# A change to a kernel

A Trainium2 kernel in Tile for eight cores. Each change is traced through the code before it is run; then its result is given, and at the end why.

## The inputs

From the reference program:

~~~python
D_MODEL = 1024
BATCH = 1
SEQ = 512
DEPTH = 1
SSD_HEADS = 16
SSD_HEAD_DIM = 64
SSD_INNER = SSD_HEADS * SSD_HEAD_DIM
SSD_GROUPS = 2
SSD_STATE = 128
SSD_CONV_DIM = SSD_INNER + 2 * SSD_GROUPS * SSD_STATE
CONV_WIDTH = 4
SSD_CHUNK = 128
ATT_HEADS = 8
ATT_KV_HEADS = 2
ATT_HEAD_DIM = 64
ATT_WIDTH = ATT_HEADS * ATT_HEAD_DIM
IDX_HEADS = 4
IDX_HEAD_DIM = 64
TOPK_MAX = 256
Q_BLOCK = 128
POOL_WINDOWS = (2, 4, 8, 16)
POOL_GROUPS = 4
POOL_GROUP_DIM = 128
POOL_WIDTH = POOL_GROUPS * POOL_GROUP_DIM
N_BRANCH = 3
FFN_HIDDEN = ((8 * D_MODEL // 3 + 255) // 256) * 256
EPS = 1e-6
IN_SIZES = (SSD_INNER, SSD_CONV_DIM, SSD_HEADS, ATT_WIDTH, ATT_KV_HEADS * ATT_HEAD_DIM, ATT_KV_HEADS * ATT_HEAD_DIM, IDX_HEADS * IDX_HEAD_DIM, IDX_HEAD_DIM, IDX_HEADS, POOL_WIDTH, N_BRANCH * D_MODEL)
kernel_name = "hybrid_ssd_dsa_pool_gated_block"
_first_inputs = setup_float32
_narrow_inputs = setup_float32
~~~

The reference program's inputs, by name, type and shape, before any split over the cores:

~~~text
x: bfloat16 [1, 512, 1024]
norm1_w: bfloat16 [1, 1024]
w_in: bfloat16 [1, 1024, 7252]
conv_w: bfloat16 [1, 4, 1536]
conv_b: bfloat16 [1, 1536]
dt_bias: bfloat16 [1, 16]
a_log: bfloat16 [1, 16]
d_skip: bfloat16 [1, 16]
ssd_norm_w: bfloat16 [1, 1024]
pool_w: bfloat16 [1, 4, 128, 128]
pool_scale: bfloat16 [1, 512]
w_up_ssd: bfloat16 [1, 1024, 1024]
w_up_attn: bfloat16 [1, 512, 1024]
w_up_pool: bfloat16 [1, 512, 1024]
w_out: bfloat16 [1, 1024, 1024]
norm2_w: bfloat16 [1, 1024]
w_ffn_in: bfloat16 [1, 1024, 5632]
w_ffn_out: bfloat16 [1, 2816, 1024]
final_norm_w: bfloat16 [1024]
~~~

## The kernel

This version passes the check below. Parts that the changes do not touch are left out, as marked.

~~~python
import concourse.bass as bass
import concourse.tile as tile
from concourse import mybir
F32 = mybir.dt.float32
BF = mybir.dt.bfloat16
ALU = mybir.AluOpType
ACTF = mybir.ActivationFunctionType
AX = mybir.AxisListType
ET = mybir.EngineType
D = 1024
T = 512
EPS = 1e-6
NEG = -1e30
Z0, X0, B0, C0, DT0, Q0, K0, V0, QI0, KI0, WI0, U0, G0 = (
    0, 1024, 2048, 2304, 2560, 2576, 3088, 3216, 3344, 3600, 3664, 3668, 4180)
FH = 2816
FS = FH // 8
MT = ((0, 128), (128, 128), (256, 96))
NB = 10
SEGO = (0, 512, 896, 1152)
def input_shard_spec():
    return {}
def kernel(tc, ins, outs):
# ... lines 24 to 28 left out
    mm = nc.tensor.matmul
    vec_, act_, pool_ = nc.vector, nc.scalar, nc.gpsimd
# ... lines 31 to 37 left out
    ):
        def bank(name, dt=F32, n=512):
            return ps.tile([128, n], dt, name=name, tag="mm")
        def v8(p):
            return p[:].rearrange("p (m q) -> p m q", m=8)
        rG = act.tile([128, 8, 3, 64], BF, name="rG")
        rP = act.tile([128, 8, 64], BF, name="rP")
        rA2 = act.tile([128, 8, 64], BF, name="rA2")
        rE1 = act.tile([128, 3, 8, 64], BF, name="rE1")
        rE2 = act.tile([128, 2, 8, 64], BF, name="rE2")
        rQ = act.tile([128, 8, 64], BF, name="rQ")
        with tc.collective(replica_groups=groups, shared_outs=[rG[:], rP[:], rA2[:], rE1[:], rE2[:], rQ[:]], sems=7) as cc:
            sG, sP, sA2, sE1, sKV, sE2, sQ = cc.sems
            def r128(v):
                return v.rearrange("(k p) -> k p", p=128)
            def wsl(c0, n):
                return w_in[:, bass.ds(c0, n)].rearrange("(k p) n -> p k n", p=128)
            chain = []
            def ld(o, i, after=None):
                d = nc.sync.dma_start(out=o, in_=i)
                prev = after if after is not None else (chain[-4] if len(chain) >= 4 else None)
                if prev is not None:
                    tc.add_manual_dep(d.ins, prev.ins.name, mybir.DependencyInfo(mybir.DependencyClass.Sync, mybir.DependencyReason.DATA),
                                      reason="queue depth")
                chain.append(d)
            def wld(name, c0, n, parts=2, after=None):
                t = wts.tile([128, 8, n], BF, name=name)
                src = wsl(c0, n)
                q = 8 // parts
                for i in range(parts):
                    ld(t[:, q * i:q * i + q, :], src[:, q * i:q * i + q, :], after)
                return t
            wqi = wts.tile([128, 8, 324], BF, name="wqi")
            act_.dma_start(out=wqi[:], in_=wsl(QI0, 324))
            w1r = cst.tile([8, 128], BF, name="w1r")
# ... lines 73 to 76 left out
            x0 = act.tile([67, D], BF, name="x0")
            nc.sync.dma_start(out=x0[3:67, :], in_=x[bass.ds(pid_sp * 64, 64), :])
            nc.sync.dma_start(out=x0[0:3, :], in_=x[bass.ds((pid_sp + 7) % 8 * 64 + 61, 3), :])
            xx = act.tile([128, 4, D], BF, name="xx")
            for n in range(4):
                nc.sync.dma_start(out=xx[:, n, :], in_=x[128 * n:128 * n + 128, :])
            rows = cst.tile([26, 128], BF, name="rows")
# ... lines 84 to 88 left out
            wBC = wts.tile([128, 8, 512], BF, name="wBC")
# ... lines 90 to 96 left out
            zrow = cst.tile([128, T], BF, name="zrow")
            vec_.memset(zrow[:], 0.0)
            epsc = cst.tile([128, 1], F32, name="epsc")
            vec_.memset(epsc[:], EPS)
            oneb = cst.tile([128, 128], BF, name="oneb")
            vec_.memset(oneb[:], 1.0)
            def warm(n):
                p = pt.tile([128, T], F32, name="warm", tag="tr")
                for _ in range(n):
                    mm(p[:], lhsT=oneb[:], rhs=zrow[:], start=True, stop=True)
            one_f = cst.tile([128, 128], F32, name="one_f")
            pool_.memset(one_f[:], 1.0)
            idf = cst.tile([128, 128], F32, name="idf")
            pool_.affine_select(out=idf[:], in_=one_f[:], compare_op=ALU.is_equal, fill=0.0, base=0,
                                pattern=[[-1, 128]], channel_multiplier=1)
            idb = cst.tile([128, 128], BF, name="idb")
            pool_.tensor_copy(out=idb[:], in_=idf[:])
            tb = cst.tile([128, 2], F32, name="tb")
            act_.activation(out=tb[:, 0:1], in_=epsc[:], func=ACTF.Sqrt)
            ftab = cst.tile([67, 8], F32, name="ftab")
            pool_.memset(ftab[:], 1.0)
            pool_.memset(ftab[0:3, 0:1], 0.0)
            flag = cst.tile([67, 1], F32, name="flag")
            pool_.tensor_copy(out=flag[:], in_=ftab[:, bass.ds(pid_g, 1)])
            dup = cst.tile([128, 128], BF, name="dup")
# ... lines 122 to 125 left out
            h2 = cst.tile([128, 6], BF, name="h2")
            for i, nm in enumerate(("dt_bias", "a_log", "d_skip")):
                pool_.dma_start(out=h2[:, 2 * i:2 * i + 2], in_=ins[nm][:, bass.ds(pid_g * 2, 2)].to_broadcast([128, 2]))
            qibd = act.tile([128, 2, 128], BF, name="qibd")
            pool_.memset(qibd[:], 0.0)
            band = cst.tile([64, 960], BF, name="band")
            pool_.memset(band[:], 0.0)
            pool_.affine_select(out=band[:], in_=band[:], compare_op=ALU.is_ge, fill=NEG, base=448,
                                pattern=[[-1, 960]], channel_multiplier=1)
            cmr = cst.tile([64, 512], BF, name="cmr")
            pool_.tensor_copy(out=cmr[:], in_=band[:, bass.ds(448 - pid_g * 64, 512)])
            which = cst.tile([1, 128], F32, name="which")
            pool_.iota(which[:].rearrange("p (b c l) -> p b c l", b=4, c=2), pattern=[[0, 4], [1, 2], [0, 16]], base=1, channel_multiplier=0,
                       allow_small_or_imprecise_dtypes=True)
            pows = cst.tile([128, NB], F32, name="pows")
            for i in range(NB):
                vec_.memset(pows[:, i:i + 1], 1.0625 * 3.0 ** -(i + 1))
            warm(8)
            vps = pt.tile([128, 64], BF, name="vps", tag="tr")
            nc.tensor.transpose(vps[:, 0:8], w1r[:, :], idb[:8, :8])
            w1 = cst.tile([128, 8], F32, name="w1")
            vec_.tensor_copy(out=w1[:], in_=vps[:, 0:8])
            warm(2)
            ssq = act.tile([128, 5, 2], F32, name="ssq")
            rms = act.tile([128, 5], F32, name="rms")
            rstd = act.tile([128, 5], F32, name="rstd")
            def sq_act(src, n, c):
                jk = act.tile([128, D], BF, name="jk", tag="segd", bufs=2)
                act_.activation(out=jk[:src.shape[0], :src.shape[1]], in_=src, func=ACTF.Square, accum_out=ssq[:src.shape[0], n, c:c + 1])
            def sq_vec(src, n, c):
                jk = act.tile([128, D], BF, name="jk", tag="segd", bufs=2)
                return vec_.scalar_tensor_tensor(out=jk[:src.shape[0], :src.shape[1]], in0=src, scalar=1.0, in1=src,
                                          op0=ALU.mult, op1=ALU.mult, accum_out=ssq[:src.shape[0], n, c:c + 1])
# ... lines 159 to 165 left out
            x0n = act.tile([67, D], BF, name="x0n", tag="L", bufs=2)
            vec_.tensor_scalar(out=x0n[:], in0=x0[:], scalar1=rstd[:67, 4:5], scalar2=flag[:], op0=ALU.mult, op1=ALU.mult)
            xwp = pt.tile([128, 8, 68], BF, name="xwp", tag="tr")
            for k in range(8):
                nc.tensor.transpose(xwp[:, k, 0:67], x0n[:, k * 128:(k + 1) * 128], idb[:67, :67])
            xw = act.tile([128, 8, 68], BF, name="xw")
# ... lines 172 to 174 left out
            xo = xw[:, :, 3:67]
            def rst(a):
                sl = slice(2 * a, 2 * a + 2)
                act_.activation(out=rms[:, sl], in_=ssq[:, sl, 0], func=ACTF.Sqrt, scale=1.0 / D, bias=epsc[:])
            def scale(a):
                sl = slice(2 * a, 2 * a + 2)
                vec_.reciprocal(out=rstd[:, sl], in_=rms[:, sl])
                for n in (2 * a, 2 * a + 1):
                    vec_.tensor_scalar(out=xx[:, n, :], in0=xx[:, n, :], scalar1=rstd[:, n:n + 1], scalar2=None, op0=ALU.mult)
            rst(0)
            sq_act(xx[:, 2, :], 2, 0)
            sE1t = act.tile([128, 3, 64], BF, name="sE1t")
# ... lines 187 to 201 left out
            wi = act.tile([128, 2], F32, name="wi")
# ... lines 203 to 205 left out
            wkv = wts.tile([128, 8, 386], BF, name="wkv")
# ... lines 207 to 213 left out
            pw = wts.tile([128, 128], BF, name="pw")
            nc.sync.dma_start(out=pw[:], in_=ins["pool_w"][0].rearrange("g c d -> (g c) d")[bass.ds(ug * 128, 128), :])
            wg = wld("wg", pid_sp * 384 + G0, 384, 4)
            rows2 = cst.tile([24, 128], BF, name="rows2")
            for i, nm in enumerate((ins["norm2_w"][0], ins["final_norm_w"], ins["ssd_norm_w"][0])):
                nc.sync.dma_start(out=rows2[8 * i:8 * i + 8, :], in_=r128(nm))
            wpa = wts.tile([128, 8, D], BF, name="wpa")
# ... lines 221 to 227 left out
            def wfull(name, src):
                t = wts.tile([128, 8, D], BF, name=name)
                for q in range(8):
                    ld(t[:, q, :], src[128 * q:128 * q + 128, :])
                return t
            wus = wfull("wus", ins["w_up_ssd"][0])
            wo = wfull("wo", ins["w_out"][0])
            wfi = wts.tile([128, 8, 2, FS], BF, name="wfi")
            wfo = wts.tile([128, 3, D], BF, name="wfo")
            def ldfi(q, after=None):
                for ab in (1, 0):
                    ld(wfi[:, 4 * q:4 * q + 4, ab, :],
                       ins["w_ffn_in"][0][512 * q:512 * q + 512, bass.ds(pid_sp * FS + ab * FH, FS)].rearrange("(k p) n -> p k n", p=128), after)
            def ldfo():
                for i, (o, n) in enumerate(MT):
                    ld(wfo[:n, i, :], ins["w_ffn_out"][0][bass.ds(pid_sp * FS + o, n), :])
# ... lines 244 to 248 left out
            cmp_ = pt.tile([128, T], F32, name="cmp", tag="tr")
            mm(cmp_[:], lhsT=dup[0:64, :], rhs=cmr[:], start=True, stop=True)
            etp = pt.tile([128, 128], BF, name="etp", tag="tr")
            nc.tensor.transpose(etp[:], dup[:], idb[:])
            cmask = cst.tile([128, 512], BF, name="cmask")
            act_.copy(out=cmask[:], in_=cmp_[:])
            et = cst.tile([128, 128], BF, name="et")
            act_.mul(out=et[:], in_=etp[:], mul=0.5)
            xT = act.tile([128, 8, T], BF, name="xT", tag="R8")
            xtp = [ps.tile([128, 2, T], BF, name="xtp", tag="mm") for _ in range(4)]
# ... lines 259 to 262 left out
            wcp = pt.tile([128, 64], F32, name="wcp", tag="tr")
            mm(wcp[:, 0:1], lhsT=which[0:1, :], rhs=one_f[0:1, 0:1], start=True, stop=True)
            wcol = cst.tile([128, 1], F32, name="wcol")
            act_.copy(out=wcol[:], in_=wcp[:, 0:1])
            vps2 = pt.tile([128, 64], BF, name="vps2", tag="tr")
            nc.tensor.transpose(vps2[:, 0:26], rows[:, :], idb[:26, :26])
            vec = cst.tile([128, 26], F32, name="vec")
# ... lines 270 to 274 left out
            for i in range(2):
                sp = bank("sp")
                mm(sp[:], lhsT=qibd[:, i, :], rhs=kiT, start=True, stop=True)
                r = act.tile([128, T], BF, name=f"relu{i}")
                vec_.tensor_scalar(out=r[:], in0=sp[:], scalar1=0.0, scalar2=wi[:, i:i + 1], op0=ALU.max, op1=ALU.mult)
                rs.append(r)
            diag = act.tile([128, 20, 128], BF, name="diag")
# ... lines 282 to 285 left out
            for b in range(4):
# ... lines 287 to 289 left out
                for k in (2 * b, 2 * b + 1):
                    if b % 2:
                        act_.activation(out=xT[:, k, :], in_=xtp[b][:, k % 2, :], func=ACTF.Copy, scale=w1[:, k:k + 1])
                    else:
                        vec_.tensor_scalar(out=xT[:, k, :], in0=xtp[b][:, k % 2, :], scalar1=w1[:, k:k + 1], scalar2=None, op0=ALU.mult)
            def proj(w, name, n=128):
                p = bank(name)
                for k in range(8):
                    mm(p[:n, :], lhsT=w(k), rhs=xT[:, k, :], start=(k == 0), stop=(k == 7))
                return p
            sE2t = act.tile([128, 8, 2, 64], BF, name="sE2t")
            def bc(t):
                p = bank("bc")
                for k in range(8):
                    mm(p[:, 0:67], lhsT=wBC[:, k, 128 * t:128 * t + 128], rhs=xw[:, k, 0:67], start=(k == 0), stop=(k == 7))
                bp = act.tile([128, 67], BF, name=f"bp{t}")
                act_.copy(out=bp[:], in_=p[:, 0:67])
                return bp
            def bconv(t, bp):
                p = bank("bcv")
                for j in range(4):
                    mm(p[:, 0:64], lhsT=diag[:, 4 + 4 * t + j, :], rhs=bp[:, j:j + 64], start=(j == 0), stop=(j == 3))
                gsl = slice(4 * (t % 2), 4 * (t % 2) + 4)
                act_.activation(out=sE2t[:, gsl, t // 2, :], in_=p[:, 0:64].unsqueeze(1).to_broadcast([128, 4, 64]), func=ACTF.Silu,
                                bias=vec[:, 21 + t:22 + t])
# ... lines 315 to 318 left out
            score = act.tile([128, T], F32, name="score")
# ... lines 320 to 325 left out
            amask = act.tile([128, T], BF, name="amask")
            def search():
                mnx = act.tile([128, 4], F32, name="mnx")
# ... lines 329 to 332 left out
                stp = act.tile([128, NB], F32, name="stp")
                off = act.tile([128, NB], F32, name="off")
                vec_.tensor_scalar(out=stp[:], in0=pows[:], scalar1=mnx[:, 2:3], scalar2=None, op0=ALU.mult)
                vec_.tensor_scalar(out=off[:], in0=stp[:], scalar1=wcol[:], scalar2=None, op0=ALU.mult)
                lo = act.tile([128, NB + 1], F32, name="lo")
                up = act.tile([128, NB + 1], F32, name="up")
                own = act.tile([128, NB + 1], F32, name="own")
                md = act.tile([128, NB + 1], F32, name="md")
                cnt = act.tile([128, NB], F32, name="cnt")
                oth = act.tile([128, NB], F32, name="oth")
# ... lines 343 to 346 left out
                ge = act.tile([128, T], BF, name="ge")
                for i in range(NB):
# ... lines 349 to 355 left out
                    vec_.scalar_tensor_tensor(out=own[:, i + 1:i + 2], in0=cnt[:, i:i + 1], scalar=127.5, in1=stp[:, i:i + 1], op0=ALU.is_ge, op1=ALU.mult)
                    vec_.scalar_tensor_tensor(out=up[:, i + 1:i + 2], in0=oth[:, i:i + 1], scalar=127.5, in1=stp[:, i:i + 1], op0=ALU.is_ge, op1=ALU.mult)
                    if i < NB - 1:
                        vec_.scalar_tensor_tensor(out=md[:, i + 1:i + 2], in0=lo[:, i:i + 1], scalar=own[:, i + 1:i + 2],
                                                  in1=off[:, i + 1:i + 2], op0=ALU.add, op1=ALU.add)
                    yield
                vec_.scalar_tensor_tensor(out=lo[:, NB:NB + 1], in0=lo[:, NB - 1:NB], scalar=up[:, NB:NB + 1], in1=own[:, NB:NB + 1],
                                          op0=ALU.add, op1=ALU.add)
                vec_.tensor_scalar(out=amask[:], in0=score[:], scalar1=lo[:, NB:NB + 1], scalar2=NEG, op0=ALU.is_lt, op1=ALU.mult)
            se = search()
            def tick(n):
                for _ in range(2 * n):
                    next(se, None)
            pad = act.tile([128, T + 3], BF, name="pad")
            pool_.memset(pad[:, 0:3], 0.0)
            p = proj(lambda k: wx[:, k, :], "xbc")
            act_.copy(out=pad[:, 3:], in_=p[:])
            e2 = bank("e2")
            for t in range(2):
                for k in range(8):
                    mm(e2[:, 64 * t:64 * t + 64], lhsT=wkv[:, k, 128 * t:128 * t + 128], rhs=xo[:, k, :], start=(k == 0), stop=(k == 7))
            act_.copy(out=sE1t[:, 1:3, :], in_=e2[:, 0:128].rearrange("p (t q) -> p t q", t=2))
            for t in (1, 2):
                cc.remote_dma_broadcast_einops(rE1[:, t], sE1t[:, t], remote_sem=sKV, repeat="R P F -> S P R F")
            tick(1)
            p = bank("cv")
            for j in range(4):
                mm(p[:], lhsT=diag[:, j, :], rhs=pad[:, j:j + T], start=(j == 0), stop=(j == 3))
            xs = act.tile([128, T], BF, name="xs")
            act_.activation(out=xs[:], in_=p[:], func=ACTF.Silu, bias=vec[:, 20:21])
            act_.activation(out=tb[:, 1:2], in_=epsc[:], func=ACTF.Softplus)
            tick(1)
            tri = cst.tile([128, 512], BF, name="tri")
            pool_.memset(tri[:], 1.0)
            pool_.affine_select(out=tri[:], in_=tri[:], compare_op=ALU.is_ge, fill=0.0, base=0,
                                pattern=[[1, 512]], channel_multiplier=-1)
            neg = cst.tile([128, 128], F32, name="neg")
            pool_.memset(neg[:], 0.0)
            pool_.affine_select(out=neg[:], in_=neg[:], compare_op=ALU.is_ge, fill=NEG, base=0,
                                pattern=[[1, 128]], channel_multiplier=-1)
            xdt = act.tile([128, 2, 4, 128], BF, name="xdt")
            pool_.memset(xdt[:], 0.0)
            qbd = act.tile([128, 4, 128], BF, name="qbd")
            pool_.memset(qbd[:], 0.0)
            dcol = act.tile([128, 1], F32, name="dcol")
            pool_.tensor_copy(out=dcol[0:64, :], in_=h2[0:64, 4:5])
            pool_.tensor_copy(out=dcol[64:128, :], in_=h2[64:128, 5:6])
            wins = cst.tile([128, 4], F32, name="wins")
            for i in range(4):
                pool_.memset(wins[:, i:i + 1], float(2 << i))
            win = cst.tile([128, 1], F32, name="win")
            pool_.tensor_copy(out=win[:], in_=wins[:, bass.ds(pid_g // 2, 1)])
            dif = cst.tile([128, 144], F32, name="dif")
            pool_.iota(dif[:], pattern=[[1, 144]], base=0, channel_multiplier=-1, allow_small_or_imprecise_dtypes=True)
            inw = cst.tile([128, 144], F32, name="inw")
            pool_.tensor_scalar(out=inw[:], in0=dif[:], scalar1=win[:], scalar2=None, op0=ALU.is_lt)
            pool_.affine_select(out=inw[:], in_=inw[:], compare_op=ALU.is_ge, fill=0.0, base=0,
                                pattern=[[1, 144]], channel_multiplier=-1)
            cnts = cst.tile([128, 2], F32, name="cnts")
            pool_.iota(cnts[:, 0:1], pattern=[[0, 1]], base=1, channel_multiplier=1, allow_small_or_imprecise_dtypes=True)
            pool_.tensor_scalar(out=cnts[:, 0:1], in0=cnts[:, 0:1], scalar1=win[:], scalar2=None, op0=ALU.min)
            pool_.tensor_copy(out=cnts[:, 1:2], in_=win[:])
            pbd = cst.tile([128, 2, 144], BF, name="pbd")
            dcn = cst.tile([128, 128], F32, name="dcn")
            for i in range(2):
                pool_.tensor_copy(out=pbd[:, i, 128:144], in_=inw[:, 128:144])
                pool_.tensor_scalar(out=dcn[:], in0=idf[:], scalar1=cnts[:, i:i + 1], scalar2=None, op0=ALU.mult)
                pool_.tensor_tensor(out=pbd[:, i, 0:128], in0=inw[:, 0:128], in1=dcn[:], op=ALU.subtract)
            ict = cst.tile([128, 17], F32, name="ict")
            pool_.iota(ict[:, 0:16], pattern=[[1, 16]], base=1, channel_multiplier=0, allow_small_or_imprecise_dtypes=True)
            pool_.tensor_scalar(out=ict[:, 0:16], in0=ict[:, 0:16], scalar1=win[:], scalar2=None, op0=ALU.min)
            pool_.tensor_copy(out=ict[:, 16:17], in_=win[:])
            us = act.tile([128, 4, 128], BF, name="us")
            dtx = act.tile([128, 4, 2], F32, name="dtx")
            for c in range(4):
                vp = bank("vp")
                for k in range(8):
                    mm(vp[:, 0:130], lhsT=xT[:, k, c * 128:(c + 1) * 128], rhs=wkv[:, k, 256:386], start=(k == 0), stop=(k == 7))
                act_.copy(out=us[:, c, :], in_=vp[:, 2:130])
                vec_.tensor_tensor(out=dtx[:, c, :], in0=vp[:, 0:2], in1=h2[:, 0:2], op=ALU.add)
                if c == 0:
                    tick(1)
            dt = act.tile([128, 4, 2], F32, name="dt")
            act_.activation(out=dt[:], in_=dtx[:], func=ACTF.Softplus)
            tp = pt.tile([128, T], BF, name="tpx", tag="tr")
            for c in range(4):
                nc.tensor.transpose(tp[:, c * 128:(c + 1) * 128], xs[:, c * 128:(c + 1) * 128], idb[:])
            tpv = tp[:].rearrange("p (c j d) -> p c j d", c=4, j=2)
            for j in range(2):
                vec_.tensor_tensor(out=xdt[:, j, :, 64 * j:64 * j + 64], in0=tpv[:, :, j, :],
                                   in1=dt[:, :, j:j + 1].to_broadcast([128, 4, 64]), op=ALU.mult)
            cc.wait_inc(sE2, 32, acquire=[rE2[:]])
            BT, CT = [rE2[:, t].rearrange("p r f -> p (r f)") for t in range(2)]
            cbt = act.tile([128, 1280], BF, name="cbt")
            for b in range(4):
                n = T - 128 * b
                p = pt.tile([128, T], F32, name="cbp", tag="tr")
                mm(p[:, :n], lhsT=BT[:, b * 128:(b + 1) * 128], rhs=CT[:, b * 128:], start=True, stop=True)
                act_.copy(out=cbt[:, SEGO[b]:SEGO[b] + n], in_=p[:, :n])
            acp = bank("acp")
            ea = act.tile([128, 2], F32, name="ea")
            act_.activation(out=ea[:], in_=h2[:, 2:4], func=ACTF.Exp)
            ah = act.tile([128, 4, 2], BF, name="ah")
            vec_.scalar_tensor_tensor(out=ah[:], in0=dt[:], scalar=-1.0, in1=ea[:].unsqueeze(1).to_broadcast([128, 4, 2]), op0=ALU.mult, op1=ALU.mult)
            acv = acp[:, 0:8].rearrange("p (c j) -> p c j", c=4)
            mm(acv, lhsT=tri[:, 0:128], rhs=ah[:], start=True, stop=False)
            for c in range(3):
                mm(acv[:, c + 1:4, :], lhsT=oneb[:], rhs=ah[:, c:c + 1, :].to_broadcast([128, 3 - c, 2]), start=False, stop=(c == 2))
            nacs = act.tile([128, 4, 2], F32, name="nacs")
            vec_.tensor_scalar(out=nacs[:], in0=acv, scalar1=-1.0, scalar2=None, op0=ALU.mult)
            abs_, segs, Ls = [], [], []
            for j in range(2):
                ab = bank("ab")
                for c in range(4):
                    mm(ab[:, 128 * c:], lhsT=ah[:, c, j:j + 1].to_broadcast([128, 128]), rhs=tri[:, :T - 128 * c], start=(c == 0), stop=(c == 3))
                segd = act.tile([128, 4, 128], F32, name="segd", tag="segd", bufs=2)
                vec_.tensor_tensor(out=segd[:], in0=ab[:].rearrange("p (b l) -> p b l", b=4),
                                   in1=neg[:].unsqueeze(1).to_broadcast([128, 4, 128]), op=ALU.add)
                abs_.append(ab)
                segs.append(segd)
            zp = proj(lambda k: wz[:, k, :], "zp")
            def decay(j):
                ab, segd = abs_[j], segs[j]
                L = act.tile([128, 1280], BF, name="L", tag="L", bufs=2)
                for b in range(4):
                    o, n = SEGO[b], T - 128 * b
                    if b < 3:
                        act_.activation(out=L[:, o + 128:o + n], in_=ab[:, 128 * b + 128:], func=ACTF.Exp, bias=nacs[:, b, j:j + 1])
                    act_.activation(out=L[:, o:o + 128], in_=segd[:, b, :], func=ACTF.Exp, bias=nacs[:, b, j:j + 1])
                Ls.append(L)
            decay(0)
            th = act.tile([128, T], BF, name="th")
            act_.activation(out=th[:], in_=zp[:], func=ACTF.Tanh, scale=0.5)
            tick(2)
            sz = act.tile([128, T], BF, name="sz")
            vec_.scalar_tensor_tensor(out=sz[:], in0=th[:], scalar=1.0, in1=zp[:], op0=ALU.add, op1=ALU.mult)
            decay(1)
            sQt = act.tile([128, 8, 64], BF, name="sQt")
            qp = proj(lambda k: wq[:, k, :], "qp", 64)
            qv = qp[0:64, :].rearrange("p (s f) -> p s f", s=8)
            act_.mul(out=sQt[0:64], in_=qv, mul=0.125)
            act_.mul(out=sQt[64:128], in_=qv, mul=0.125)
            cc.remote_dma_broadcast_einops(rQ[:], sQt[:], remote_sem=sQ, rearrange="R P S F -> S P R F")
            icr = cst.tile([128, 17], F32, name="icr")
            vec_.reciprocal(out=icr[:], in_=ict[:])
            pp = bank("pp")
            for c in range(4):
                mm(pp[:, 128 * c:128 * c + 128], lhsT=us[:, c, :], rhs=pbd[:, min(c, 1), 0:128], start=(c == 0), stop=False)
            for c in range(3):
                mm(pp[:, 128 * c + 128:128 * c + 144], lhsT=us[:, c, :], rhs=pbd[:, 1, 128:144], start=False, stop=(c == 2))
            plb = act.tile([128, T], BF, name="plb")
            act_.activation(out=plb[:, 16:], in_=pp[:, 16:], func=ACTF.Copy, scale=icr[:, 16:17])
            sGt = act.tile([128, 8, 3, 64], BF, name="sGt")
            def gate(b):
                p = proj(lambda k: wg[:, k, 128 * b:128 * b + 128], "gp")
                act_.activation(out=sGt[:, :, b, :], in_=p[:].rearrange("p (s f) -> p s f", s=8), func=ACTF.Tanh, scale=0.5)
            yp = bank("yp")
            gate(0)
            for j in range(2):
                tick(1)
                vec_.tensor_tensor(out=Ls[j][:], in0=Ls[j][:], in1=cbt[:], op=ALU.mult)
                for b in range(4):
                    o, n = SEGO[b], T - 128 * b
                    mm(yp[:, 128 * b:], lhsT=xdt[:, j, b, :], rhs=Ls[j][:, o:o + n], start=(j == 0 and b == 0), stop=(j == 1 and b == 3))
                if j == 0:
                    gate(1)
                    vec_.tensor_tensor(out=plb[:, 0:16], in0=pp[:, 0:16], in1=icr[:, 0:16], op=ALU.mult)
            sPt = act.tile([128, 8, 64], BF, name="sPt")
            mp = bank("mp")
            mm(mp[:], lhsT=pw[:], rhs=plb[:], start=True, stop=True)
            act_.activation(out=sPt[:], in_=mp[:].rearrange("p (s f) -> p s f", s=8), func=ACTF.Copy, scale=vec[:, 25:26])
            cc.remote_dma_broadcast_einops(rP[:], sPt[:], remote_sem=sP, rearrange="R P S F -> S P R F")
            gate(2)
            cc.remote_dma_broadcast_einops(rG[:].rearrange("p r t f -> p r (t f)"), sGt[:].rearrange("p r t f -> p r (t f)"),
                                           remote_sem=sG, rearrange="R P S F -> S P R F")
            cc.wait_inc(sKV, 32, acquire=[rE1[:, 1:3]])
            vtp = pt.tile([128, T], BF, name="vtp", tag="tr")
            for c in range(4):
                nc.tensor.transpose(vtp[:, c * 128:(c + 1) * 128], rE1[:, 2, 2 * c:2 * c + 2].rearrange("p r f -> p (r f)"), idb[:])
            v2 = act.tile([128, 4, 128], BF, name="v2")
            act_.copy(out=v2[:], in_=vtp[:].rearrange("p (c d) -> p c d", c=4))
            kT = rE1[:, 1].rearrange("p r f -> p (r f)")
            cc.wait_inc(sQ, 16, acquire=[rQ[:]])
            for a in range(2):
                pool_.tensor_copy(out=qbd[64 * a:64 * a + 64, :, 64 * a:64 * a + 64], in_=rQ[64 * a:64 * a + 64, 4 * a:4 * a + 4, :])
            for _ in se:
                pass
            y1 = act.tile([128, T], F32, name="y1")
            vec_.scalar_tensor_tensor(out=y1[:], in0=xs[:], scalar=dcol[:], in1=yp[:], op0=ALU.mult, op1=ALU.add)
            sA2t = act.tile([128, 8, 64], BF, name="sA2t")
            vec_.scalar_tensor_tensor(out=sA2t[:].rearrange("p s f -> p (s f)"), in0=y1[:], scalar=0.5, in1=sz[:], op0=ALU.mult, op1=ALU.mult)
            cc.remote_dma_broadcast_einops(rA2[:], sA2t[:], remote_sem=sA2, rearrange="R P S F -> S P R F")
            vps3 = pt.tile([128, 64], BF, name="vps3", tag="tr")
            nc.tensor.transpose(vps3[:, 0:24], rows2[:, :], idb[:24, :24])
            vec2 = cst.tile([128, 24], F32, name="vec2")
            act_.copy(out=vec2[:], in_=vps3[:, 0:24])
            xop = pt.tile([128, 8, 68], BF, name="xop", tag="tr")
            for k in range(8):
                nc.tensor.transpose(xop[:, k, 0:67], x0[:, k * 128:(k + 1) * 128], idb[:67, :67])
            xoT = act.tile([128, 8, 64], BF, name="xoT")
            act_.copy(out=xoT[:], in_=xop[:, :, 3:67])
            w2h = act.tile([128, 8], F32, name="w2h")
            xw2 = act.tile([128, 8, 64], F32, name="xw2")
# ... lines 559 to 561 left out
            att = act.tile([128, 8, T], BF, name="att", tag="xx")
# ... lines 563 to 570 left out
            for i in range(4):
                mx = act.tile([128, 4], F32, name=f"mx{i}")
# ... lines 573 to 577 left out
            def prob(i):
                vec_.reciprocal(out=mxs[i][:, 2:3], in_=mxs[i][:, 1:2])
                pn = act.tile([128, T], BF, name=f"pn{i}", tag="pn", bufs=2)
                vec_.tensor_scalar(out=pn[:], in0=prs[i], scalar1=mxs[i][:, 2:3], scalar2=None, op0=ALU.mult)
                tp = pt.tile([128, T], BF, name="tpp", tag="tr")
                for c in range(4):
                    nc.tensor.transpose(tp[:, c * 128:(c + 1) * 128], pn[:, c * 128:(c + 1) * 128], idb[:])
                return tp[:].rearrange("p (c q) -> p c q", c=4)
            ya = act.tile([128, 4, 64], BF, name="ya")
            ops = []
            def pv(i):
                op = bank("op")
                for c in range(4):
                    mm(op[:, 0:128], lhsT=v2[:, c, :], rhs=pT[:, c, i, :], start=(c == 0), stop=(c == 3))
                ops.append(op)
            def yae(i):
                vec_.tensor_copy(out=ya[0:64, i, :], in_=ops[i][0:64, 0:64])
                act_.copy(out=ya[64:128, i, :], in_=ops[i][64:128, 64:128])
            def bq(r):
                return r[:].unsqueeze(1).to_broadcast([128, 8, 64])
            def bm(c0):
                return vec2[:, c0:c0 + 8].unsqueeze(2).to_broadcast([128, 8, 64])
            cc.wait_inc(sP, 16, acquire=[rP[:]])
# ... lines 601 to 625 left out
            yw = act.tile([128, 8, 64], BF, name="yw")
            nsq = act.tile([128, 8, 64], BF, name="nsq", tag="sq")
# ... lines 628 to 636 left out
            nya = act.tile([128, 64], F32, name="nya")
# ... lines 638 to 644 left out
            m1 = act.tile([128, 8, 64], F32, name="m1")
            m2 = act.tile([128, 8, 64], F32, name="m2", tag="segd", bufs=2)
            m3 = act.tile([128, 8, 64], F32, name="m3")
            g0 = act.tile([128, 8, 64], F32, name="g0", tag="score")
            mg = act.tile([128, 8, 64], BF, name="mg")
            vec_.scalar_tensor_tensor(out=m1[:], in0=gv[:, 16:24], scalar=1.0, in1=v8(u1), op0=ALU.add, op1=ALU.mult)
            vec_.scalar_tensor_tensor(out=m2[:], in0=gv[:, 8:16], scalar=1.0, in1=v8(u2), op0=ALU.add, op1=ALU.mult)
            ry = act.tile([128, 64], F32, name="ry")
# ... lines 653 to 660 left out
            hT = act.tile([128, 8, 64], F32, name="hT")
            hw = act.tile([128, 8, 64], BF, name="hw")
        rHt = wts.tile([128, 2, 8, 4, 64], BF, name="rHt", tag="wBC")
        rH = [rHt[:, q] for q in range(2)]
        rR = act.tile([128, 8, 64], F32, name="rR", tag="y1")
        rC = [wts.tile([128, 8, 4, 64], BF, name=f"rC{i}", tag=("wg", "wkv")[i]) for i in range(2)]
        rOb = wts.tile([128, 8, 1024], BF, name="rOb", tag="wpa")
        rO = [rOb[0:64, 4 * q:4 * q + 4].rearrange("p a (b c) -> p (a b) c", b=2) for q in range(2)]
        with tc.collective(replica_groups=groups, shared_outs=[rH[0], rH[1], rR[:], rC[0][:], rC[1][:], rO[0], rO[1]], sems=7) as cc:
# ... lines 670 to 688 left out
            n2q = act.tile([128, 8, 64], BF, name="n2q", tag="sq")
# ... lines 690 to 696 left out
            n2a = act.tile([128, 64], F32, name="n2a")
            act_.activation(out=n2a[:], in_=n2p[:, 0:64], func=ACTF.Sqrt, scale=1.0 / D, bias=epsc[:])
            r2 = act.tile([128, 64], F32, name="r2")
# ... lines 700 to 714 left out
            for i, (o, n) in enumerate(MT):
                bns.append(act.tile([128, T], BF, name=f"bn{i}", tag=f"bn{i}"))
                ans.append(act.tile([128, T], F32, name="an", tag="segd", bufs=2))
                sls.append(act.tile([128, T], BF, name=f"sl{i}", tag="pn", bufs=2))
                acts.append(act.tile([128, T], BF, name=f"ac{i}", tag=f"relu{i}" if i < 2 else "ge"))
            def evac(i):
                o, n = MT[i]
                vec_.tensor_tensor(out=bns[i][:n, :], in0=fb[2 * i + 1][:n, :], in1=rRf[:n, :], op=ALU.mult)
                vec_.tensor_tensor(out=ans[i][:n, :], in0=fb[2 * i][:n, :], in1=rRf[:n, :], op=ALU.mult)
                act_.activation(out=sls[i][:n, :], in_=ans[i][:n, :], func=ACTF.Silu)
            def prod(i):
                n = MT[i][1]
                vec_.tensor_tensor(out=acts[i][:n, :], in0=sls[i][:n, :], in1=bns[i][:n, :], op=ALU.mult)
# ... lines 728 to 733 left out
            sCb = act.tile([128, 2, 8, 4, 64], BF, name="sCb", tag="R8")
# ... lines 735 to 751 left out
            h3 = act.tile([128, 8, 64], F32, name="h3", tag="m1")
            h3w = act.tile([128, 8, 64], BF, name="h3w")
            sq3 = act.tile([128, 8, 64], BF, name="sq3", tag="sq")
            s3p = bank("s3p")
            op = pt.tile([64, D], BF, name="opt", tag="tr")
# ... lines 757 to 771 left out
            r3 = act.tile([64, 2], F32, name="r3")
            act_.activation(out=r3[:, 0:1], in_=s3p[:64, 0:1], func=ACTF.Sqrt, scale=1.0 / D, bias=epsc[:64])
            vec_.reciprocal(out=r3[:, 1:2], in_=r3[:, 0:1])
            sOt = act.tile([64, D], BF, name="sOt")
# ... lines 776 to 784 left out
~~~

## The check

Each version is built for the chip and then run in the instruction-level simulator with its race detector on. The run must end, and the outputs must be finite and agree with the reference within bounds. A version can fail by a data race, a semaphore race, a deadlock, NaN or inf, wrong values, a read of memory that it has not written, or a refusal by the build. The simulator fills memory that was never written with NaN and refuses most reads of bytes that still belong to an earlier tile. Tile gives a tile its slot at its first write; tiles of one tag take their slots in the order in which the code first writes them, while other ready work may be reordered; a deadlock over slots is found when the kernel is built.

## Change 1, to the kernel above

~~~diff
--- before.py
+++ after.py
@@ -140,6 +140,39 @@
             pows = cst.tile([128, NB], F32, name="pows")
             for i in range(NB):
                 vec_.memset(pows[:, i:i + 1], 1.0625 * 3.0 ** -(i + 1))
+            tri = cst.tile([128, 512], BF, name="tri")
+            pool_.memset(tri[:], 1.0)
+            pool_.affine_select(out=tri[:], in_=tri[:], compare_op=ALU.is_ge, fill=0.0, base=0,
+                                pattern=[[1, 512]], channel_multiplier=-1)
+            neg = cst.tile([128, 128], F32, name="neg")
+            pool_.memset(neg[:], 0.0)
+            pool_.affine_select(out=neg[:], in_=neg[:], compare_op=ALU.is_ge, fill=NEG, base=0,
+                                pattern=[[1, 128]], channel_multiplier=-1)
+            wins = cst.tile([128, 4], F32, name="wins")
+            for i in range(4):
+                pool_.memset(wins[:, i:i + 1], float(2 << i))
+            win = cst.tile([128, 1], F32, name="win")
+            pool_.tensor_copy(out=win[:], in_=wins[:, bass.ds(pid_g // 2, 1)])
+            dif = cst.tile([128, 144], F32, name="dif")
+            pool_.iota(dif[:], pattern=[[1, 144]], base=0, channel_multiplier=-1, allow_small_or_imprecise_dtypes=True)
+            inw = cst.tile([128, 144], F32, name="inw")
+            pool_.tensor_scalar(out=inw[:], in0=dif[:], scalar1=win[:], scalar2=None, op0=ALU.is_lt)
+            pool_.affine_select(out=inw[:], in_=inw[:], compare_op=ALU.is_ge, fill=0.0, base=0,
+                                pattern=[[1, 144]], channel_multiplier=-1)
+            cnts = cst.tile([128, 2], F32, name="cnts")
+            pool_.iota(cnts[:, 0:1], pattern=[[0, 1]], base=1, channel_multiplier=1, allow_small_or_imprecise_dtypes=True)
+            pool_.tensor_scalar(out=cnts[:, 0:1], in0=cnts[:, 0:1], scalar1=win[:], scalar2=None, op0=ALU.min)
+            pool_.tensor_copy(out=cnts[:, 1:2], in_=win[:])
+            pbd = cst.tile([128, 2, 144], BF, name="pbd")
+            dcn = cst.tile([128, 128], F32, name="dcn")
+            for i in range(2):
+                pool_.tensor_copy(out=pbd[:, i, 128:144], in_=inw[:, 128:144])
+                pool_.tensor_scalar(out=dcn[:], in0=idf[:], scalar1=cnts[:, i:i + 1], scalar2=None, op0=ALU.mult)
+                pool_.tensor_tensor(out=pbd[:, i, 0:128], in0=inw[:, 0:128], in1=dcn[:], op=ALU.subtract)
+            ict = cst.tile([128, 17], F32, name="ict")
+            pool_.iota(ict[:, 0:16], pattern=[[1, 16]], base=1, channel_multiplier=0, allow_small_or_imprecise_dtypes=True)
+            pool_.tensor_scalar(out=ict[:, 0:16], in0=ict[:, 0:16], scalar1=win[:], scalar2=None, op0=ALU.min)
+            pool_.tensor_copy(out=ict[:, 16:17], in_=win[:])
             warm(8)
             vps = pt.tile([128, 64], BF, name="vps", tag="tr")
             nc.tensor.transpose(vps[:, 0:8], w1r[:, :], idb[:8, :8])
@@ -368,31 +401,6 @@
                     next(se, None)
             pad = act.tile([128, T + 3], BF, name="pad")
             pool_.memset(pad[:, 0:3], 0.0)
-            p = proj(lambda k: wx[:, k, :], "xbc")
-            act_.copy(out=pad[:, 3:], in_=p[:])
-            e2 = bank("e2")
-            for t in range(2):
-                for k in range(8):
-                    mm(e2[:, 64 * t:64 * t + 64], lhsT=wkv[:, k, 128 * t:128 * t + 128], rhs=xo[:, k, :], start=(k == 0), stop=(k == 7))
-            act_.copy(out=sE1t[:, 1:3, :], in_=e2[:, 0:128].rearrange("p (t q) -> p t q", t=2))
-            for t in (1, 2):
-                cc.remote_dma_broadcast_einops(rE1[:, t], sE1t[:, t], remote_sem=sKV, repeat="R P F -> S P R F")
-            tick(1)
-            p = bank("cv")
-            for j in range(4):
-                mm(p[:], lhsT=diag[:, j, :], rhs=pad[:, j:j + T], start=(j == 0), stop=(j == 3))
-            xs = act.tile([128, T], BF, name="xs")
-            act_.activation(out=xs[:], in_=p[:], func=ACTF.Silu, bias=vec[:, 20:21])
-            act_.activation(out=tb[:, 1:2], in_=epsc[:], func=ACTF.Softplus)
-            tick(1)
-            tri = cst.tile([128, 512], BF, name="tri")
-            pool_.memset(tri[:], 1.0)
-            pool_.affine_select(out=tri[:], in_=tri[:], compare_op=ALU.is_ge, fill=0.0, base=0,
-                                pattern=[[1, 512]], channel_multiplier=-1)
-            neg = cst.tile([128, 128], F32, name="neg")
-            pool_.memset(neg[:], 0.0)
-            pool_.affine_select(out=neg[:], in_=neg[:], compare_op=ALU.is_ge, fill=NEG, base=0,
-                                pattern=[[1, 128]], channel_multiplier=-1)
             xdt = act.tile([128, 2, 4, 128], BF, name="xdt")
             pool_.memset(xdt[:], 0.0)
             qbd = act.tile([128, 4, 128], BF, name="qbd")
@@ -400,104 +408,103 @@
             dcol = act.tile([128, 1], F32, name="dcol")
             pool_.tensor_copy(out=dcol[0:64, :], in_=h2[0:64, 4:5])
             pool_.tensor_copy(out=dcol[64:128, :], in_=h2[64:128, 5:6])
-            wins = cst.tile([128, 4], F32, name="wins")
-            for i in range(4):
-                pool_.memset(wins[:, i:i + 1], float(2 << i))
-            win = cst.tile([128, 1], F32, name="win")
-            pool_.tensor_copy(out=win[:], in_=wins[:, bass.ds(pid_g // 2, 1)])
-            dif = cst.tile([128, 144], F32, name="dif")
-            pool_.iota(dif[:], pattern=[[1, 144]], base=0, channel_multiplier=-1, allow_small_or_imprecise_dtypes=True)
-            inw = cst.tile([128, 144], F32, name="inw")
-            pool_.tensor_scalar(out=inw[:], in0=dif[:], scalar1=win[:], scalar2=None, op0=ALU.is_lt)
-            pool_.affine_select(out=inw[:], in_=inw[:], compare_op=ALU.is_ge, fill=0.0, base=0,
-                                pattern=[[1, 144]], channel_multiplier=-1)
-            cnts = cst.tile([128, 2], F32, name="cnts")
-            pool_.iota(cnts[:, 0:1], pattern=[[0, 1]], base=1, channel_multiplier=1, allow_small_or_imprecise_dtypes=True)
-            pool_.tensor_scalar(out=cnts[:, 0:1], in0=cnts[:, 0:1], scalar1=win[:], scalar2=None, op0=ALU.min)
-            pool_.tensor_copy(out=cnts[:, 1:2], in_=win[:])
-            pbd = cst.tile([128, 2, 144], BF, name="pbd")
-            dcn = cst.tile([128, 128], F32, name="dcn")
-            for i in range(2):
-                pool_.tensor_copy(out=pbd[:, i, 128:144], in_=inw[:, 128:144])
-                pool_.tensor_scalar(out=dcn[:], in0=idf[:], scalar1=cnts[:, i:i + 1], scalar2=None, op0=ALU.mult)
-                pool_.tensor_tensor(out=pbd[:, i, 0:128], in0=inw[:, 0:128], in1=dcn[:], op=ALU.subtract)
-            ict = cst.tile([128, 17], F32, name="ict")
-            pool_.iota(ict[:, 0:16], pattern=[[1, 16]], base=1, channel_multiplier=0, allow_small_or_imprecise_dtypes=True)
-            pool_.tensor_scalar(out=ict[:, 0:16], in0=ict[:, 0:16], scalar1=win[:], scalar2=None, op0=ALU.min)
-            pool_.tensor_copy(out=ict[:, 16:17], in_=win[:])
+            p = proj(lambda k: wx[:, k, :], "xbc")
+            act_.copy(out=pad[:, 3:], in_=p[:])
+            e2 = bank("e2")
+            for t in range(2):
+                for k in range(8):
+                    mm(e2[:, 64 * t:64 * t + 64], lhsT=wkv[:, k, 128 * t:128 * t + 128], rhs=xo[:, k, :], start=(k == 0), stop=(k == 7))
+            act_.copy(out=sE1t[:, 1:3, :], in_=e2[:, 0:128].rearrange("p (t q) -> p t q", t=2))
+            for t in (1, 2):
+                cc.remote_dma_broadcast_einops(rE1[:, t], sE1t[:, t], remote_sem=sKV, repeat="R P F -> S P R F")
             us = act.tile([128, 4, 128], BF, name="us")
             dtx = act.tile([128, 4, 2], F32, name="dtx")
+            vps_ = []
+            def du(c):
+                vp = bank("vp")
+                for k in range(8):
+                    mm(vp[:, 0:130], lhsT=xT[:, k, c * 128:(c + 1) * 128], rhs=wkv[:, k, 256:386], start=(k == 0), stop=(k == 7))
+                vps_.append(vp)
+            du(0)
+            p = bank("cv")
+            for j in range(4):
+                mm(p[:], lhsT=diag[:, j, :], rhs=pad[:, j:j + T], start=(j == 0), stop=(j == 3))
+            xs = act.tile([128, T], BF, name="xs")
+            act_.activation(out=xs[:], in_=p[:], func=ACTF.Silu, bias=vec[:, 20:21])
+            act_.activation(out=tb[:, 1:2], in_=epsc[:], func=ACTF.Softplus)
+            for c in (1, 2, 3):
+                du(c)
             for c in range(4):
-                vp = bank("vp")
-                for k in range(8):
-                    mm(vp[:, 0:130], lhsT=xT[:, k, c * 128:(c + 1) * 128], rhs=wkv[:, k, 256:386], start=(k == 0), stop=(k == 7))
-                act_.copy(out=us[:, c, :], in_=vp[:, 2:130])
-                vec_.tensor_tensor(out=dtx[:, c, :], in0=vp[:, 0:2], in1=h2[:, 0:2], op=ALU.add)
-                if c == 0:
-                    tick(1)
-            dt = act.tile([128, 4, 2], F32, name="dt")
-            act_.activation(out=dt[:], in_=dtx[:], func=ACTF.Softplus)
+                act_.copy(out=us[:, c, :], in_=vps_[c][:, 2:130])
+                pool_.tensor_tensor(out=dtx[:, c, :], in0=vps_[c][:, 0:2], in1=h2[:, 0:2], op=ALU.add)
             tp = pt.tile([128, T], BF, name="tpx", tag="tr")
             for c in range(4):
                 nc.tensor.transpose(tp[:, c * 128:(c + 1) * 128], xs[:, c * 128:(c + 1) * 128], idb[:])
-            tpv = tp[:].rearrange("p (c j d) -> p c j d", c=4, j=2)
-            for j in range(2):
-                vec_.tensor_tensor(out=xdt[:, j, :, 64 * j:64 * j + 64], in0=tpv[:, :, j, :],
-                                   in1=dt[:, :, j:j + 1].to_broadcast([128, 4, 64]), op=ALU.mult)
+            zp = proj(lambda k: wz[:, k, :], "zp")
             cc.wait_inc(sE2, 32, acquire=[rE2[:]])
             BT, CT = [rE2[:, t].rearrange("p r f -> p (r f)") for t in range(2)]
             cbt = act.tile([128, 1280], BF, name="cbt")
-            for b in range(4):
+            def cb_(b):
                 n = T - 128 * b
                 p = pt.tile([128, T], F32, name="cbp", tag="tr")
                 mm(p[:, :n], lhsT=BT[:, b * 128:(b + 1) * 128], rhs=CT[:, b * 128:], start=True, stop=True)
                 act_.copy(out=cbt[:, SEGO[b]:SEGO[b] + n], in_=p[:, :n])
-            acp = bank("acp")
+            dt = act.tile([128, 4, 2], F32, name="dt")
+            act_.activation(out=dt[:], in_=dtx[:], func=ACTF.Softplus)
+            cb_(0)
             ea = act.tile([128, 2], F32, name="ea")
             act_.activation(out=ea[:], in_=h2[:, 2:4], func=ACTF.Exp)
+            tpv = tp[:].rearrange("p (c j d) -> p c j d", c=4, j=2)
+            for j in range(2):
+                pool_.tensor_tensor(out=xdt[:, j, :, 64 * j:64 * j + 64], in0=tpv[:, :, j, :],
+                                    in1=dt[:, :, j:j + 1].to_broadcast([128, 4, 64]), op=ALU.mult)
             ah = act.tile([128, 4, 2], BF, name="ah")
-            vec_.scalar_tensor_tensor(out=ah[:], in0=dt[:], scalar=-1.0, in1=ea[:].unsqueeze(1).to_broadcast([128, 4, 2]), op0=ALU.mult, op1=ALU.mult)
+            nea = act.tile([128, 2], F32, name="nea")
+            pool_.tensor_scalar(out=nea[:], in0=ea[:], scalar1=-1.0, scalar2=None, op0=ALU.mult)
+            pool_.tensor_tensor(out=ah[:], in0=dt[:], in1=nea[:].unsqueeze(1).to_broadcast([128, 4, 2]), op=ALU.mult)
+            for b in (1, 2, 3):
+                cb_(b)
+            icr = cst.tile([128, 17], F32, name="icr")
+            vec_.reciprocal(out=icr[:], in_=ict[:])
+            tick(6)
+            acp = bank("acp")
             acv = acp[:, 0:8].rearrange("p (c j) -> p c j", c=4)
             mm(acv, lhsT=tri[:, 0:128], rhs=ah[:], start=True, stop=False)
             for c in range(3):
                 mm(acv[:, c + 1:4, :], lhsT=oneb[:], rhs=ah[:, c:c + 1, :].to_broadcast([128, 3 - c, 2]), start=False, stop=(c == 2))
             nacs = act.tile([128, 4, 2], F32, name="nacs")
-            vec_.tensor_scalar(out=nacs[:], in0=acv, scalar1=-1.0, scalar2=None, op0=ALU.mult)
+            act_.mul(out=nacs[:], in_=acv, mul=-1.0)
             abs_, segs, Ls = [], [], []
             for j in range(2):
                 ab = bank("ab")
                 for c in range(4):
                     mm(ab[:, 128 * c:], lhsT=ah[:, c, j:j + 1].to_broadcast([128, 128]), rhs=tri[:, :T - 128 * c], start=(c == 0), stop=(c == 3))
                 segd = act.tile([128, 4, 128], F32, name="segd", tag="segd", bufs=2)
-                vec_.tensor_tensor(out=segd[:], in0=ab[:].rearrange("p (b l) -> p b l", b=4),
-                                   in1=neg[:].unsqueeze(1).to_broadcast([128, 4, 128]), op=ALU.add)
+                pool_.tensor_tensor(out=segd[:], in0=ab[:].rearrange("p (b l) -> p b l", b=4),
+                                    in1=neg[:].unsqueeze(1).to_broadcast([128, 4, 128]), op=ALU.add)
                 abs_.append(ab)
                 segs.append(segd)
-            zp = proj(lambda k: wz[:, k, :], "zp")
             def decay(j):
                 ab, segd = abs_[j], segs[j]
                 L = act.tile([128, 1280], BF, name="L", tag="L", bufs=2)
+                for b in range(3):
+                    o, n = SEGO[b], T - 128 * b
+                    act_.activation(out=L[:, o + 128:o + n], in_=ab[:, 128 * b + 128:], func=ACTF.Exp, bias=nacs[:, b, j:j + 1])
                 for b in range(4):
-                    o, n = SEGO[b], T - 128 * b
-                    if b < 3:
-                        act_.activation(out=L[:, o + 128:o + n], in_=ab[:, 128 * b + 128:], func=ACTF.Exp, bias=nacs[:, b, j:j + 1])
+                    o = SEGO[b]
                     act_.activation(out=L[:, o:o + 128], in_=segd[:, b, :], func=ACTF.Exp, bias=nacs[:, b, j:j + 1])
                 Ls.append(L)
-            decay(0)
+            sQt = act.tile([128, 8, 64], BF, name="sQt")
+            qp = proj(lambda k: wq[:, k, :], "qp", 64)
             th = act.tile([128, T], BF, name="th")
             act_.activation(out=th[:], in_=zp[:], func=ACTF.Tanh, scale=0.5)
-            tick(2)
             sz = act.tile([128, T], BF, name="sz")
             vec_.scalar_tensor_tensor(out=sz[:], in0=th[:], scalar=1.0, in1=zp[:], op0=ALU.add, op1=ALU.mult)
-            decay(1)
-            sQt = act.tile([128, 8, 64], BF, name="sQt")
-            qp = proj(lambda k: wq[:, k, :], "qp", 64)
+            decay(0)
             qv = qp[0:64, :].rearrange("p (s f) -> p s f", s=8)
             act_.mul(out=sQt[0:64], in_=qv, mul=0.125)
             act_.mul(out=sQt[64:128], in_=qv, mul=0.125)
             cc.remote_dma_broadcast_einops(rQ[:], sQt[:], remote_sem=sQ, rearrange="R P S F -> S P R F")
-            icr = cst.tile([128, 17], F32, name="icr")
-            vec_.reciprocal(out=icr[:], in_=ict[:])
             pp = bank("pp")
             for c in range(4):
                 mm(pp[:, 128 * c:128 * c + 128], lhsT=us[:, c, :], rhs=pbd[:, min(c, 1), 0:128], start=(c == 0), stop=False)
@@ -509,23 +516,25 @@
             def gate(b):
                 p = proj(lambda k: wg[:, k, 128 * b:128 * b + 128], "gp")
                 act_.activation(out=sGt[:, :, b, :], in_=p[:].rearrange("p (s f) -> p s f", s=8), func=ACTF.Tanh, scale=0.5)
-            yp = bank("yp")
-            gate(0)
-            for j in range(2):
-                tick(1)
-                vec_.tensor_tensor(out=Ls[j][:], in0=Ls[j][:], in1=cbt[:], op=ALU.mult)
+            def ydiag(j):
+                pool_.tensor_tensor(out=Ls[j][:], in0=Ls[j][:], in1=cbt[:], op=ALU.mult)
                 for b in range(4):
                     o, n = SEGO[b], T - 128 * b
                     mm(yp[:, 128 * b:], lhsT=xdt[:, j, b, :], rhs=Ls[j][:, o:o + n], start=(j == 0 and b == 0), stop=(j == 1 and b == 3))
-                if j == 0:
-                    gate(1)
-                    vec_.tensor_tensor(out=plb[:, 0:16], in0=pp[:, 0:16], in1=icr[:, 0:16], op=ALU.mult)
+            pool_.tensor_tensor(out=plb[:, 0:16], in0=pp[:, 0:16], in1=icr[:, 0:16], op=ALU.mult)
+            yp = bank("yp")
+            gate(0)
+            decay(1)
+            tick(2)
             sPt = act.tile([128, 8, 64], BF, name="sPt")
             mp = bank("mp")
             mm(mp[:], lhsT=pw[:], rhs=plb[:], start=True, stop=True)
             act_.activation(out=sPt[:], in_=mp[:].rearrange("p (s f) -> p s f", s=8), func=ACTF.Copy, scale=vec[:, 25:26])
             cc.remote_dma_broadcast_einops(rP[:], sPt[:], remote_sem=sP, rearrange="R P S F -> S P R F")
+            gate(1)
+            ydiag(0)
             gate(2)
+            ydiag(1)
             cc.remote_dma_broadcast_einops(rG[:].rearrange("p r t f -> p r (t f)"), sGt[:].rearrange("p r t f -> p r (t f)"),
                                            remote_sem=sG, rearrange="R P S F -> S P R F")
             cc.wait_inc(sKV, 32, acquire=[rE1[:, 1:3]])
~~~

### Trace

1. Hunks, in order.
   - Hunk 1: `tri`, `neg`, `wins`, `win`, `dif`, `inw`, `cnts`, `pbd`, `dcn`, `ict` are built before `warm(8)`, all in pool `cst` on `pool_`.
   - Hunk 2: the old places of `tri` and `neg` are removed. The "xbc", "e2" and "cv" work and the two `sKV` broadcasts leave the head of the region.
   - Hunk 3a: "xbc", "e2" and the `sKV` broadcasts return after `dcol`. `du(c)` fills four "vp" banks kept in `vps_`, with "cv" between the first and second.
   - Hunk 3b: evacuation of `vps_[c]` is split between `act_.copy` and `pool_.tensor_tensor` into `dtx`. `zp` is projected early. `cb_(b)` uses tag "tr".
   - Hunk 3c: the `xdt` products, `ah` (with a new `nea`) and the `segd` adds go to `pool_`. `nacs` goes to `act_`. `icr` moves up, and there is one `tick(6)`.
   - Hunk 3d: `decay` is split into two loops. `qp` is projected before `decay(0)`.
   - Hunk 4: `ydiag(j)` replaces the inline loop. The `Ls[j]` product and the head of `plb` go to `pool_`. Gates are reordered among them. The last `tick(2)` stays before `sPt`.

2. Hunk 1, reads before writes. The moved block reads `idf` in `in0=idf[:]`. `idf` is written by `pool_.affine_select(out=idf[:], ...)` above the insertion. `pid_g` already serves `ftab[:, bass.ds(pid_g, 1)]` earlier. `wins`, `dif`, `inw`, `cnts` and `dcn` are each written before they are read inside the block. With i = 0 the `dcn` scalar is `cnts[:, 0:1]`, and with i = 1 it is `cnts[:, 1:2]`, both written. Every operand is SBUF on GpSimd. The same ten tiles appear once as before, so `cst` does not grow. This hunk closes by those lines.

3. Does moving `tri` leave a later reader without it? The readers are `lhsT=tri[:, 0:128]` and `rhs=tri[:, :T - 128 * c]`, both after it. `neg` is read in the `segd` add, also after it. `pbd` is read by "pp". All keep their names.

4. Hunk 3a, names and accumulation. "xbc" writes `pad[:, 3:]` and the memset writes `pad[:, 0:3]`. "cv" reads `pad[:, j:j + T]` for j = 0..3, at most column 515 of T + 3 = 515, so it stays in range. "e2" writes columns 0 to 127 in two groups, t = 0 and then t = 1, each started with `start=(k == 0)`. The first group is complete before the second starts, as in the earlier text. The two `sKV` broadcasts still pair with `cc.wait_inc(sKV, 32, ...)`.

5. Could four held "vp" banks stop the PE? `du(0)` takes one, "cv" one, and `du(1)` to `du(3)` three more, so about five are live until the copies run. PSUM has 8 banks per partition. The `ps` and `pt` buffer counts are in the left-out lines, so the exact margin cannot be formed. "cv" is released by the `xs` activation, which depends on `pad`, `diag` and `vec` but on no "vp" evacuation. Nothing printed closes a cycle here.

6. Hunk 3b, legality of the evacuation. `vp = bank("vp")` comes from `ps.tile(...)` with tag "mm", and `mm(vp[:, 0:130], ...)` writes it. TensorE writes only PSUM, so `vps_[c]` is in PSUM. The new line is `pool_.tensor_tensor(out=dtx[:, c, :], in0=vps_[c][:, 0:2], in1=h2[:, 0:2], op=ALU.add)`. Is `pool_` really GpSimd? The line `vec_, act_, pool_ = nc.vector, nc.scalar, nc.gpsimd` says so. It is not an `nc.any` operation, so no engine choice can redirect it.

7. The rule for it: the Trainium skill's page "PSUM — Partial Sum Buffer" states that GpSimd has neither a read nor a write port to PSUM, and that any GpSimd operation with a PSUM operand fails the compiler back end's verifier. At c = 0 the operand is columns 0 and 1 of a PSUM bank, and c = 1, 2 and 3 are the same. No data value or schedule matters. The refusal falls on the first such instruction, before any simulation.

8. The other operands moved to `pool_`, each tested the same way.
   - `xdt` product: `in0=tpv[:, :, j, :]`, where `tpv` views `tp`, a `pt.tile` written by `nc.tensor.transpose`. It is PSUM, so illegal for j = 0 and j = 1.
   - `segd` add: `in0=ab[:].rearrange(...)`, where `ab = bank("ab")`. It is PSUM, so illegal twice.
   - `plb` head: `in0=pp[:, 0:16]`, where `pp = bank("pp")`. It is PSUM, so illegal.
   - `nea`: `ea` is an `act.tile` of float32 [128, 2], and the output is the same shape in SBUF. Legal.
   - `ah`: `dt` and `nea` broadcast to [128, 4, 2] are SBUF. Legal.
   - `Ls[j]` product: `Ls[j]` and `cbt` are SBUF tiles of 1280 BF columns. Legal.
   
   Nine instructions carry a forbidden operand: 4 + 2 + 2 + 1.

9. `act_.mul(out=nacs[:], in_=acv, mul=-1.0)` reads PSUM on ScalarE, which may read it, and writes SBUF. Its value is the negation, as before. The sign in `ah` is also kept: `dt * (-1 * ea)` equals the old `(dt * -1) * ea`.

10. Tag "tr" in hunk 3b: `tp` stays live until the `xdt` products, and `cb_(0)` takes another slot before those products are traced. Does a cycle form? The `xdt` products need `dt`, which needs `dtx`, and neither needs a "cbp" tile. With one slot in `pt`, `cb_(0)` would wait for the products. `ea` follows the `cbt` copy on ScalarE, but the products do not need `ea`. The products can therefore run and free the slot. No cycle is shown.

11. Hunks 3d and 4. `decay` covers the same segments. b = 0 writes columns 128 to 511, b = 1 writes 640 to 895, b = 2 writes 1024 to 1151, and the second loop writes the four diagonal blocks up to column 1279. `ydiag` reads `yp` only when called, after `yp = bank("yp")`. `start` is true only at j = 0, b = 0 over all 512 columns, and `gate(2)` between the two calls uses another bank. `Ls` has two entries by `ydiag(0)`, since `decay(1)` comes before it.

12. The search generator yields twice in each of its NB = 10 iterations. `tick(6)` advances it 12 times, `tick(2)` advances it 4 times more, and the later `for _ in se` runs the rest. `amask` is written before its use. This place is closed.

13. Weighing: the dataflow, semaphores and accumulation order hold on the printed lines. A slot deadlock stays a remote possibility, since the pool sizes are left out. The certain fault is the PSUM operands on GpSimd, first in `dtx`, then in `xdt`, `segd` and `plb`. It depends on neither schedule nor values, and it is met when the kernel is built. The forecast is a refusal by the build.

Verdict before the run: the build refuses it (chance of passing: 2 in 100).

### Result

The version was refused by the build.

~~~text
ValueError: I-646 (InstTensorTensor): ins[0], tensor 'vp_601', is in PSUM, which the Pool engine (nc.gpsimd) cannot read or write, and the compiler refuses it. Issue this instruction on nc.vector or nc.scalar, or give it a tensor in SBUF
~~~

## Trying a fix

Steps 6 to 8 hold: I-646's `ins[0]`, PSUM tensor `vp_601`, is the `dtx` add's `in0=vps_[c][:, 0:2]` on `nc.gpsimd`. The repair needs a PSUM-capable engine there and at step 8's `xdt`, `segd` and `plb` sites; `vec_` already ran these four forms.

~~~diff
--- before.py
+++ after.py
@@ -437,5 +437,5 @@
             for c in range(4):
                 act_.copy(out=us[:, c, :], in_=vps_[c][:, 2:130])
-                pool_.tensor_tensor(out=dtx[:, c, :], in0=vps_[c][:, 0:2], in1=h2[:, 0:2], op=ALU.add)
+                vec_.tensor_tensor(out=dtx[:, c, :], in0=vps_[c][:, 0:2], in1=h2[:, 0:2], op=ALU.add)
             tp = pt.tile([128, T], BF, name="tpx", tag="tr")
             for c in range(4):
@@ -457,5 +457,5 @@
             tpv = tp[:].rearrange("p (c j d) -> p c j d", c=4, j=2)
             for j in range(2):
-                pool_.tensor_tensor(out=xdt[:, j, :, 64 * j:64 * j + 64], in0=tpv[:, :, j, :],
+                vec_.tensor_tensor(out=xdt[:, j, :, 64 * j:64 * j + 64], in0=tpv[:, :, j, :],
                                     in1=dt[:, :, j:j + 1].to_broadcast([128, 4, 64]), op=ALU.mult)
             ah = act.tile([128, 4, 2], BF, name="ah")
@@ -481,5 +481,5 @@
                     mm(ab[:, 128 * c:], lhsT=ah[:, c, j:j + 1].to_broadcast([128, 128]), rhs=tri[:, :T - 128 * c], start=(c == 0), stop=(c == 3))
                 segd = act.tile([128, 4, 128], F32, name="segd", tag="segd", bufs=2)
-                pool_.tensor_tensor(out=segd[:], in0=ab[:].rearrange("p (b l) -> p b l", b=4),
+                vec_.tensor_tensor(out=segd[:], in0=ab[:].rearrange("p (b l) -> p b l", b=4),
                                     in1=neg[:].unsqueeze(1).to_broadcast([128, 4, 128]), op=ALU.add)
                 abs_.append(ab)
@@ -522,5 +522,5 @@
                     o, n = SEGO[b], T - 128 * b
                     mm(yp[:, 128 * b:], lhsT=xdt[:, j, b, :], rhs=Ls[j][:, o:o + n], start=(j == 0 and b == 0), stop=(j == 1 and b == 3))
-            pool_.tensor_tensor(out=plb[:, 0:16], in0=pp[:, 0:16], in1=icr[:, 0:16], op=ALU.mult)
+            vec_.tensor_tensor(out=plb[:, 0:16], in0=pp[:, 0:16], in1=icr[:, 0:16], op=ALU.mult)
             yp = bank("yp")
             gate(0)
~~~

All nine forbidden instructions now run on VectorE with one PSUM input each; the Pool work that remains reads SBUF. No tile or byte is added. The remaining risk is a slot cycle hidden by the refusal, since the counts of `ps` and `pt` are left out. Yet by data each "vp", "tpx", "ab" and "pp" release depends on no later bank of its tag, so a pass is likely. Chance of passing: 88 in 100.

The patched version passed the check.

The run confirms that the patched version builds and passes; it was not run on a chip. The patch cures the fault. It gives up the move to GpSimd for nine instructions, while `nea`, `ah` and the `Ls[j]` products stay on `pool_` and the new order is kept. The four hunks were tested together, so none is proven alone. No further place to mend shows in the printed lines.

## Why change 1 failed

The rule that decides the case is that GpSimd can neither read nor write PSUM. The build's message states it, and so does the Trainium skill's page "PSUM — Partial Sum Buffer". Before the change, `vec_` performed these reads, and VectorE may take one tensor input from PSUM. Each of the moved operations has just one such input, so the same reads were legal there.

On a chip. The build refuses this version, so no program exists and nothing reaches a chip.

The trace in hindsight. The forecast was right. Step 6 decided it by tracing `vps_[c]` to `ps` and `pool_` to `nc.gpsimd`; step 7 added the rule. Step 8's count of nine holds.

Step 4 is false in "at most column 515": `pad[:, j:j + T]` at j = 3 covers columns 3 to 514. Its in-range verdict stands. Step 1's "The last `tick(2)` stays before `sPt`" holds in program order, but the call moved: the old `tick(2)` stood between `th` and `sz`, and the new one follows `decay(1)`.

Steps 5 and 10 rest on left-out pool sizes. The refusal settles neither slot doubt for the failing version. The patched version keeps its tiles and their order and builds, so no slot deadlock arises there, with the nine instructions on VectorE.

To carry over. When elementwise work is moved from VectorE to GpSimd, trace every operand back to its pool through views and lists such as `tpv`, `vps_` and `abs_`. An operand in PSUM must stay on VectorE or ScalarE, or be copied to SBUF first.
